# A change to a kernel

A Trainium2 kernel in raw Bass. Each change is traced through the code before it is run; then its result is given, and at the end why.

## The inputs

From the reference program:

~~~python
D_MODEL = 1024
BATCH = 1
SEQ = 1024
DEPTH = 1
D_SSM = 512
SSM_GROUP = 16
N_SSM_GROUPS = D_SSM // SSM_GROUP
SSM_STATE = 64
D_ATTN = D_MODEL - D_SSM
HEAD_DIM = 64
N_Q_HEADS = D_ATTN // HEAD_DIM
N_KV_HEADS = 2
Q_PER_KV = N_Q_HEADS // N_KV_HEADS
KV_DIM = N_KV_HEADS * HEAD_DIM
D_IN = D_SSM + D_ATTN + 2 * KV_DIM
WINDOW = 128
BLOCK = 128
N_BUCKETS = 32
MAX_DISTANCE = 128
D_FF = 2816
CONV_WIDTH = 3
N_MOD = 6
EPS = 1e-6
NEG_INF = -1e30
GRID_W = 64
CTX_LEN = 256
HG_DK = 128
HG_WIDTH = D_MODEL // 2
HG_HEADS = HG_WIDTH // HG_DK
HG_CHUNK = 64
SC_WIDTH = D_MODEL // 4
SC_TAPS = 3
SG_WIDTH = D_MODEL // 4
SG_HEADS = 4
SG_HEAD_DIM = SG_WIDTH // SG_HEADS
SG_CHUNK = 128
MIX_WIDTH = HG_WIDTH + SC_WIDTH + SG_WIDTH
HG_STATE_COLS = 3 * HG_WIDTH
IN_COLS = 5 * HG_WIDTH + 3 * SC_WIDTH + 2 * SG_WIDTH
ALPHA = (2 * DEPTH) ** 0.25
BETA = (8 * DEPTH) ** -0.25
TINY = 1e-30
O_Q = 3 * HG_WIDTH
O_G = 4 * HG_WIDTH
O_SC = 5 * HG_WIDTH
O_SG = O_SC + 3 * SC_WIDTH
def setup_inputs(seed=0):
    out = dict(first_inputs(seed))
    for name, value in second_inputs(seed + 1).items():
        if name != "x":
            out[name + "_2"] = value
    return out
def setup_inputs(seed=0):
    import zlib
    import numpy as np
    out = dict(_drawn_inputs(seed))
    spreads = {}
    factors = {'norm1_w': 3.841,
     'lam_re': 64.0,
     'lam_im': 29.76,
     'log_dt': 35.008,
     'ssm_b_re': 41.672,
     'ssm_b_im': 42.84,
     'ssm_c_re': 43.432,
     'ssm_c_im': 40.272,
     'b_glu': 8.0,
     'q_norm_w': 8.0,
     'k_norm_w': 8.0,
     'sinks': 173.711,
     'out_norm_ssm': 4.94,
     'out_norm_attn': 5.012,
     'norm2_w': 3.887,
     'conv_b': 8.0,
     'ctx_2': 85.911,
     'c_ctx_2': 5.48,
     'hg_norm_g_2': 2.819,
     'sg_ln_g_2': 2.716}
    for name, (base, spread) in spreads.items():
        noise = np.random.default_rng([zlib.crc32(name.encode()), seed]).standard_normal(out[name].shape)
        drawn = base * np.exp(spread * noise) if base else spread * noise
        out[name] = jnp.asarray(drawn.astype(out[name].dtype))
    for name, factor in factors.items():
        out[name] = (out[name] * factor).astype(out[name].dtype)
    return out
~~~

## The kernel

This version passes the check below. Parts that the changes do not touch are left out, as marked.

~~~python
import math
from contextlib import ExitStack
import numpy as np
import concourse.bass as bass
from concourse import mybir
F32 = mybir.dt.float32
BF16 = mybir.dt.bfloat16
I32 = mybir.dt.int32
U32 = mybir.dt.uint32
ALU = mybir.AluOpType
ACT = mybir.ActivationFunctionType
AX = mybir.AxisListType
P = 128
T = 1024
HALF = 512
D = 1024
KD = D // P
EPS = 1e-6
D_SSM, SSM_GROUP, N_GROUPS, SSM_STATE = 512, 16, 32, 64
U_TILES = D_SSM // P
S_TILES = N_GROUPS * SSM_STATE // P
SPU = S_TILES // U_TILES
HEAD_DIM, N_Q, N_KV = 64, 8, 2
D_ATTN = N_Q * HEAD_DIM
A_TILES = D_ATTN // P
KV_DIM = N_KV * HEAD_DIM
D_IN = D_SSM + D_ATTN + 2 * KV_DIM
WINDOW = 128
NB = T // WINDOW
N_BUCKETS, MAX_DISTANCE = 32, 128
NEG_INF = -1e30
D_FF = 2816
FT = D_FF // P
STEP = 8
STEPS = T // STEP
GRID_W = 64
GRID_H = T // GRID_W
CTX = 256
TT = CTX + T
HG_DK, HG_HEADS, HG_WIDTH = 128, 4, 512
SC_WIDTH, SG_WIDTH, SG_HEADS, SG_HD = 256, 256, 4, 64
# ... lines 42 to 48 left out
NCH = TT // CHUNK
# ... lines 50 to 52 left out
    exact = N_BUCKETS // 2
# ... lines 54 to 56 left out
RB = 384
def bucket_selection():
    sel = np.zeros((N_BUCKETS + 1, RB), np.float32)
# ... lines 60 to 80 left out
ARENA = 31400
class Kernel:
    def __init__(self, nc, ins, out, ctx):
        self.nc, self.ins, self.out, self.ctx = nc, ins, out, ctx
# ... lines 85 to 88 left out
        self.ones = self.sb("ones", [P, P])
        self.halves = self.sb("halves", [P, P])
        self.mod1 = self.sb("mod1", [P, 6, KD])
        self.mod2 = self.sb("mod2", [P, 6, KD, 2])
        self.gain = self.sb("gain", [P, 2, KD])
        self.cact = self.sb("cact", [P, 3, KD])
        self.xT = self.sb("xT", [P, KD, T])
        self.hT = self.sb("hT", [P, 2, KD, TT], BF16)
        self.eps = self.sb("eps", [P, 1])
        self.arena = self.sb("arena", [P, ARENA])
        self.sink = self.sb("sink", [P, N_Q])
        self.masks = self.sb("masks", [P, 2, len(LEVELS), P])
# ... lines 101 to 103 left out
        self.ps = ctx.enter_context(nc.psum_tensor("ps", [P, 8, HALF], F32))
        self.x_back, self.x_saved, self.c_in = self.sem("x_back"), self.sem("x_saved"), self.sem("c_in")
# ... lines 106 to 109 left out
    def sem(self, name):
        self.n_sems += 1
        s = self.stage_ctx.enter_context(self.nc.semaphore(f"{name}_{self.n_sems}"))
        self.stage_sems.append(s)
        return s
# ... lines 115 to 125 left out
    def col(self, name, i=0, n=1):
        r = ROW_OF[name] + i
        return self.vec[:, r:r + n]
    def ar(self, at, *shape):
        n = int(np.prod(shape))
        assert at + n <= ARENA, (at, n)
        v = self.arena[:, at:at + n]
        names = "abcd"[:len(shape)]
        if len(shape) == 1:
            return v
        return v.rearrange(f"p ({' '.join(names)}) -> p {' '.join(names)}",
                           **{x: s for x, s in zip(names, shape)})
# ... lines 138 to 147 left out
class WeightStream:
    def __init__(self, k, sources, used, raw_at, split_at, n_k=KD, width=P, n_raw=2, parts=None):
        self.sources, self.used, self.n_k, self.width = sources, used, n_k, width
# ... lines 151 to 157 left out
        self.loaded = [k.sem(f"weights_in{i}") for i in range(n_raw)]
        self.hi_done, self.lo_done = map(k.sem, ("hi_done", "lo_done"))
    def load(self, sp, n):
        r = n % self.n_raw
        if n >= self.n_raw:
            sp.wait_ge(self.lo_done, n - self.n_raw + 1)
        w = self.width // len(self.sources[n])
        for i, piece in enumerate(self.sources[n]):
            sp.dma_start(self.raw[:, r, :, i * w:(i + 1) * w], piece).then_inc(self.loaded[r], 16)
# ... lines 167 to 179 left out
def chained(eng, sem, start=0):
    count = [start]
    def link(instruction):
        count[0] += 1
        instruction.then_inc(sem, 1)
        eng.wait_ge(sem, count[0])
    return link
M_W = N_VT * P + T // P * D
M_BLOCKS = M_W + 2 * KD * D
def stage_load(k):
    nc, ins = k.nc, k.ins
    raw = k.ar(0, N_VT, P)
    x_rows = k.ar(N_VT * P, T // P, D)
    w = k.ar(M_W, 2, KD, D)
    w_src = ins["w_mod"].rearrange("o (k p) (m n) -> m p (o k) n", p=P, m=6)
    w_strips = w.rearrange("p m k (f g r) -> p m k f g r", g=4, r=32)
    blocks = k.ar(M_BLOCKS, 2, KD, 32)
# ... lines 197 to 202 stand in the diff
    mod_rows = [k.ps[:, 2 + m, 0:KD * 32] for m in range(2)]
    def row_view(name, n):
        a = ins[name]
# ... lines 206 to 222 left out
    with nc.Block() as block:
        @block.sync
        def _(sp):
            for t in range(T // P):
                sp.dma_start(x_rows[:, t, :], ins["x"][0, t * P:(t + 1) * P, :]).then_inc(x_in[t // 4], 16)
# ... lines 228 to 233 stand in the diff
            pool.memset(k.ones[:, :], 1.0).then_inc(made, 1)
            pool.memset(k.eps[:, :], EPS).then_inc(made, 1)
            pool.memset(k.halves[:, :], 0.0).then_inc(made, 1)
            pool.wait_ge(made, 4)
            pool.affine_select(out=k.ident[:, :], in_=k.ident[:, :], compare_op=ALU.not_equal, fill=1.0,
                               base=0, pattern=[[-1, P]], channel_multiplier=1).then_inc(made, 1)
            pool.wait_ge(made, 5)
            pool.memset(k.halves[0:64, 0:64], 1.0).then_inc(made, 1)
            pool.memset(k.halves[64:128, 64:128], 1.0).then_inc(made, 1)
        @block.scalar
# ... lines 244 to 254 stand in the diff
            for unit in range(n_units):
                g, f = divmod(unit, KD)
                pe.wait_ge(x_in[g], 16 * 4)
                if unit >= 6:
                    pe.wait_ge(copied, unit - 5)
                for n, t in enumerate(groups[g]):
# ... lines 261 to 272 stand in the diff
                m = i // 4
                pe.wait_ge(w_in[i], 16)
                for kt in range(2 * (i % 4), 2 * (i % 4) + 2):
                    for g in range(4):
                        last = pe.matmul(mod_rows[m][32 * g:32 * g + 1, :], k.cact[:, 0, kt:kt + 1],
# ... lines 278 to 283 stand in the diff
                g, f = divmod(unit, KD)
                dve.wait_ge(turned, unit + 1)
                dve.tensor_copy(k.xT[:, f, g * HALF:(g + 1) * HALF], k.ps[:, 2 + unit % 6, :]).then_inc(copied, 1)
            dve.wait_ge(turned, n_units + 1)
            dve.tensor_copy(k.vec[:, 0:min(N_ROWS, 4 * P)], k.ps[:, 0, 0:min(N_ROWS, 4 * P)]).then_inc(copied, 1)
            dve.tensor_copy(k.vec[:, 4 * P:N_ROWS], k.ps[:, 1, 0:N_ROWS - 4 * P]).then_inc(copied, 1)
            dve.wait_ge(copied, n_units + 2)
# ... lines 291 to 293 left out
            lb = k.col("hg_lb_2", 0, 2 * HG_HEADS)
            dve.tensor_tensor(p_exp, lb, lb, ALU.subtract).then_inc(subtracted, 1)
            dve.wait_ge(exped, 1)
            link(dve.reciprocal(p_sum, p_exp))
# ... lines 298 to 303 stand in the diff
                dve.wait_ge(mod_turned, m + 1)
                dve.tensor_tensor(k.mod1[:, m, :], blocks[:, m, :, 0], k.col("b_mod", m * KD, KD), ALU.add)
class LateModulation:
    def __init__(self, k):
        self.k = k
        w1, w2 = (k.ins[name].rearrange("o (k p) n -> p (o k) n", p=P) for name in ("w_mod", "ada_w_2"))
        self.chunks = [(w1[:, :, c:c + CTX], 1, c // P) for c in range(2 * D, 6 * D, CTX)] + \
                      [(w2[:, :, c:c + CTX], 2, c // P) for c in range(0, 6 * D, CTX)]
        self.w = [scratch_x(k)(2 * i * T, KD, 2, 4, 32) for i in range(3)]
        self.turned = k.ar(L_TURNED, 2, 32)
        self.made, self.taken, self.cleared, self.order = map(k.sem, ("late_made", "late_taken", "late_cleared", "late_order"))
        self.loaded = [k.sem(f"late_loaded{i}") for i in range(3)]
    def rows(self, c):
        return self.k.ps[:, 7 if c < LATE_ATT else 6 + c % 2, 0:CTX // 4]
    def sync(self, sp, chunks):
        for c in chunks:
            if c >= 3:
                sp.wait_ge(self.made, c - 2)
            sp.dma_start(self.w[c % 3].rearrange("p k f g r -> p k (f g r)"), self.chunks[c][0]).then_inc(self.loaded[c % 3], 16)
# ... lines 323 to 326 left out
    def pe(self, pe, chunks):
        for c in chunks:
            _, m, _ = self.chunks[c]
            pe.wait_ge(self.cleared, 1 if c < LATE_ATT else 2)
            pe.wait_ge(self.loaded[c % 3], 16 * (c // 3 + 1))
            same_bank = 1 if c <= LATE_ATT else 2
            if c >= same_bank:
                pe.wait_ge(self.taken, c + 1 - same_bank)
            for kt in range(KD):
                for g in range(4):
                    vectors = self.k.cact[:, 0, kt:kt + 1] if m == 1 else self.k.cact[:, 1:3, kt]
                    last = pe.matmul(self.rows(c)[32 * g:32 * g + m, :], vectors, self.w[c % 3][:, kt, :, g, :],
                                     start=kt == 0, stop=kt == KD - 1, skip_group_check=True)
            last.then_inc(self.made, 1)
# ... lines 341 to 365 left out
class Norm:
    def __init__(self, k, gain_index, src, dst, tiles, width, shift, weight, scale, centre=False, tokens=T, tmp_at=0,
                 split=None, bank=0, sum_banks=None, keep=False, eps=None):
        self.sum_banks = sum_banks or [bank + n for n in range(4)]
        self.k, self.gain_index, self.src, self.dst, self.tiles, self.width = k, gain_index, src, dst, tiles, width
        self.shift, self.weight, self.scale, self.centre, self.split, self.keep = shift, weight, scale, centre, split, keep
        self.halves = [(a, min(a + HALF, tokens)) for a in range(0, tokens, HALF)]
        width_of_half = min(HALF, tokens)
        self.sq = k.ar(tmp_at, 4, width_of_half)
        self.rstd = k.ar(tmp_at + 4 * width_of_half, tokens)
        self.centred_src = src if not centre else (dst or src)
        self.eps = k.eps[:, 0:1] if eps is None else eps
# ... lines 378 to 380 left out
            k.sem, ("sqd", "used", "summed", "normed", "meaned", "centred", "v_ord", "logged", "rooted", "hi_done", "final",
                    "norm_ready"))
    def steps(self, halves=(0, 1)):
        return [(n * self.tiles + t, n, a, b, t) for n, (a, b) in enumerate(self.halves) if n in halves
                for t in range(self.tiles)]
    def sum_bank(self, n):
        a, b = self.halves[n % 2]
        return self.k.ps[:, self.sum_banks[n], 0:b - a]
# ... lines 389 to 406 left out
    def pe_means(self, pe, halves=(0, 1)):
# ... lines 408 to 412 left out
    def pe_sums(self, pe, halves=(0, 1)):
        for n, (a, b) in enumerate(self.halves):
            if n in halves:
                pe.wait_ge(self.used, (n + 1) * self.tiles)
                pe.matmul(self.sum_bank(n), self.k.ones[:, :], self.rstd[:, a:b], start=True, stop=True).then_inc(self.summed, 1)
# ... lines 418 to 422 left out
    def pe(self, pe):
        if self.centre:
            self.pe_means(pe)
        self.pe_sums(pe)
    def act_square(self, act, i, a, b, t):
        if i >= 4:
            act.wait_ge(self.used, i - 3)
        if self.centre:
            act.wait_ge(self.centred, i + 1)
        if self.dst is None and self.split is not None and i == self.tiles:
            act.wait_ge(self.ready, self.tiles)
        act.activation(self.sq[:, i % 4, 0:b - a], self.centred_src(t)[:, a:b], ACT.Square)\
           .then_inc(self.sqd, 1)
    def act_squares(self, act, halves=(0, 1)):
        for i, n, a, b, t in self.steps(halves):
            self.act_square(act, i, a, b, t)
    def act_root(self, act, n, tile_by_tile=False):
        a, b = self.halves[n]
        if tile_by_tile:
            act.wait_ge(self.used, (n + 1) * self.tiles)
        else:
            act.wait_ge(self.summed, n + 1)
        act.activation(self.rstd[:, a:b], self.sum_bank(n), ACT.Ln, bias=self.eps, scale=1.0 / self.width)\
# ... lines 446 to 451 stand in the diff
                continue
            act.wait_ge(self.normed, i + 1)
            dst = self.scaled(i, a, b, t)
            how = dict(func=ACT.Copy) if self.shift is None else dict(func=ACT.Identity, bias=self.shift(t))
            if self.split is not None:
                act.activation(self.split(t, 0)[:, a:b], dst, **how).then_inc(self.hi_done, 1)
            if self.split is None or self.keep:
                act.activation(dst, dst, **how).then_inc(self.final, 1)
    def act_finish(self, act):
        for n in range(len(self.halves)):
            self.act_root(act, n)
        self.act_affine(act)
    def dve_gain(self, dve):
        self.link = link = chained(dve, self.v_ord)
        if self.scale is not None:
            g = self.k.gain[:, self.gain_index, :]
            link(dve.tensor_scalar(g, self.scale[0], 1.0, None, ALU.add))
            if self.scale[1] is not None:
                link(dve.tensor_tensor(g, g, self.scale[1], ALU.mult))
# ... lines 471 to 479 left out
    def dve_stats(self, dve, halves=(0, 1)):
        steps = self.steps(halves)
        lag = 2 if self.centre else 0
        for j in range(len(steps) + lag):
            if self.centre and j < len(steps):
                i, n, a, b, t = steps[j]
                self.dve_centre_tile(dve, i, n, a, b, t)
            if j >= lag:
                i, n, a, b, t = steps[j - lag]
                self.dve_add(dve, i, a, b, t)
    def dve_centre(self, dve):
        self.dve_gain(dve)
        self.dve_stats(dve)
# ... lines 493 to 499 left out
    def dve_split(self, dve, i, n, a, b, t):
# ... lines 501 to 506 left out
        else:
            dve.scalar_tensor_tensor(lo, value, self.shift(t), hi, ALU.add, ALU.subtract).then_inc(self.ready, 1)
    def dve_finish(self, dve, halves=(0, 1), tiles=None):
        steps = [x for x in self.steps(halves) if tiles is None or x[4] in tiles]
        if self.centre:
            dve.wait_ge(self.centred, steps[-1][0] + 1)
        for j in range(len(steps) + 2):
            if j < len(steps):
                self.dve_scale(dve, *steps[j])
            if self.split is not None and j >= 2:
                self.dve_split(dve, *steps[j - 2])
# ... lines 518 to 526 stand in the diff
A_V = A_K + 2 * T
A_BIAS = A_V + NB * KV_DIM
A_ATT = A_BIAS + N_Q * 2 * WINDOW
A_WK = A_ATT
A_STREAM = A_WK + KD * P
A_TAB = A_STREAM + 2 * KD * P + 32
# ... lines 533 to 535 left out
A_H = ARENA - KD * T
L_TURNED = ARENA - CTX // 4
QK_TILES = A_TILES + 1
def stream_units(k, pe, stream, units, rhs, made, read, wait_parts=None):
# ... lines 540 to 581 left out
class SsmParams:
# ... lines 583 to 589 left out
        self.b_bar, self.b_raw = (k.ar(at, 2, S_TILES, SSM_GROUP) for at in (A_BBAR, A_TMP))
        self.tmp = k.ar(A_TMP + 512, 2, S_TILES * SSM_GROUP)
        self.sel, self.ldt = k.ar(A_TMP + 1024, P), k.ar(A_TMP + 1024 + P, S_TILES)
# ... lines 593 to 599 left out
        self.dve, self.link = dve, chained(dve, self.order)
    def product(self, out, a, b, t):
        link, tt = self.link, self.dve.tensor_tensor
# ... lines 603 to 608 left out
    def step_sizes(self, src):
        s, link, ts, tt = self.s, self.link, self.dve.tensor_scalar, self.dve.tensor_tensor
        link(self.dve.tensor_copy(s(self.T1), src))
        exp_steps(self.dve, link, s(self.DT), s(self.T1), s(self.NN), s(self.R))
        link(ts(s(self.LR), self.lam_re, -1e-4, None, ALU.min))
        link(tt(s(self.T1), s(self.DT), s(self.LR), ALU.mult))
        exp_steps(self.dve, link, s(self.MAG), s(self.T1), s(self.NN), s(self.R))
    def angles(self):
        s, link, ts, tt, stt = (self.s, self.link, self.dve.tensor_scalar, self.dve.tensor_tensor,
                                self.dve.scalar_tensor_tensor)
# ... lines 619 to 626 left out
        for dst, first in ((SN, 13), (CS, 14)):
# ... lines 628 to 637 left out
        s, link, tt, power = self.s, self.link, self.dve.tensor_tensor, self.power
# ... lines 639 to 648 left out
    def inputs(self, b_in):
        s, link, ts, tt = self.s, self.link, self.dve.tensor_scalar, self.dve.tensor_tensor
        T1, T2, DEN, FR, FI, AM1, LR = self.T1, self.T2, self.DEN, self.FR, self.FI, self.AM1, self.LR
        aim, lam_im, b_raw, b_bar = self.power[:, 1, 0, :], self.lam_im, self.b_raw, self.b_bar
# ... lines 653 to 676 left out
        link, tt, stt, s = self.link, self.dve.tensor_tensor, self.dve.scalar_tensor_tensor, self.s
# ... lines 678 to 689 left out
    def extend_table(self, i):
        n, tab, shape = 1 << i, self.tab, (P, S_TILES, 1 << i)
        w = self.w[1 + i % 2]
        self.product([tab[:, c, :, n:2 * n] for c in range(2)], [tab[:, c, :, 0:n] for c in range(2)],
                     [x.unsqueeze(2).to_broadcast(shape) for x in w],
                     [self.tab_tmp[:, a, 0:S_TILES * n].rearrange("p (a b) -> p a b", b=n) for a in range(4)])
# ... lines 696 to 702 stand in the diff
    h, xs = k.ar(A_H, KD, T), scratch_x(k)
# ... lines 704 to 711 stand in the diff
    root, var, fix = (xs(2 * T + i * HALF, HALF)[0:64] for i in range(3))
# ... lines 713 to 719 stand in the diff
    rows_dram = k.rows_dram.ap()
    made_q, made_u = k.sem("made_q"), k.sem("made_u")
# ... lines 722 to 734 stand in the diff
            sp.dma_start(table[0:N_BUCKETS, :], ins["rel_bias"]).then_inc(loaded, 16)
            sp.dma_start(sel[0:N_BUCKETS + 1, :], ins["bucket_sel"]).then_inc(loaded, 16)
# ... lines 737 to 763 stand in the diff
            pool.wait_ge(mark_set, 1)
# ... lines 765 to 775 stand in the diff
            pool.affine_select(out=sel_[0:2, :], in_=sel_[0:2, :], compare_op=ALU.is_ge, fill=0.0, base=0,
                               pattern=[[1, P]], channel_multiplier=-64).then_inc(sel_set, 1)
            pool.wait_ge(sel_set, 2)
            pool.affine_select(out=sel_[0:2, :], in_=sel_[0:2, :], compare_op=ALU.is_ge, fill=0.0, base=63,
                               pattern=[[-1, P]], channel_multiplier=64).then_inc(sel_set, 1)
        @block.tensor
        def _(pe):
            def window(n):
                return mark[:, 2 * A_TILES - 2 * n:2 * A_TILES - 2 * n + 32]
            def exact_half(n, p, half):
                for kt in range(KD):
                    if n == 0:
                        pe.wait_ge(norm.final, half * KD + kt + 1)
# ... lines 789 to 797 left out
            def head_sums(n):
                pe.wait_ge(sqd, n + 1)
                for half in range(2):
                    last = pe.matmul(k.ps[32 * half:32 * half + 32, 6, :], window(n),
                                     sq[:, n % 2, half * HALF:(half + 1) * HALF], start=n == 0, stop=n == QK_TILES - 1,
                                     skip_group_check=True)
# ... lines 804 to 815 left out
            def values(i, p, earlier):
                pe.wait_ge(read, earlier)
                for t in range(4):
                    b = 4 * i + t
                    last = split_matmuls(pe, [k.ps[:, 2 * p, t * P:(t + 1) * P]],
                                         lambda s, kt: k.hT[:, s, kt, CTX + b * P:CTX + (b + 1) * P],
                                         lambda s, kt, i: stream.part(U_TILES, s, kt), KD)
                last.then_inc(v_made, 1)
# ... lines 824 to 858 stand in the diff
            exact_unit(4, 1)
            head_sums(2)
            head_sums(3)
# ... lines 862 to 866 left out
            pe.wait_ge(spread_taken, 2)
            roots_to_rows(4, 3)
            pe.wait_ge(read, QK_TILES + 1)
# ... lines 870 to 877 left out
            stream.ready(pe, U_TILES)
            values(0, 1, QK_TILES + 3)
# ... lines 880 to 887 stand in the diff
                if n >= 2:
                    act.wait_ge(summed, n - 1)
                act.activation(sq[:, n % 2, :], qk[n], ACT.Square).then_inc(sqd, 1)
                if n == 1:
                    stream.hi(act, 0)
                    stream.hi(act, 1)
            act.wait_ge(averaged, 1)
            act.activation(root, var, ACT.Ln).then_inc(logged, 1)
            act.wait_ge(logged, 1)
            act.activation(root, root, ACT.Exp, scale=-0.5).then_inc(rooted, 1)
# ... lines 898 to 900 left out
        def _(dve):
# ... lines 902 to 908 left out
                                pair(k, p).rearrange("p (c j) -> p j c", j=STEP)).then_inc(read, 1)
            def scale_rows(i, n, p):
# ... lines 911 to 929 stand in the diff
                if n == 0:
                    params.angles()
                if n == 1:
                    params.powers()
                    stream.lo(dve, 0)
                    stream.lo(dve, 1)
                if n == 2:
                    params.inputs(b_in)
                if n == 3:
                    dve.wait_ge(k.x_saved, 16)
                    params.start_table()
                    for i in range(4):
                        params.extend_table(i)
                if n == 4:
                    params.extend_table(4)
            take_steps(0, 2)
            dve.wait_ge(summed, QK_TILES)
            dve.tensor_scalar(var, k.ps[0:64, 6, :], 1.0 / HEAD_DIM, EPS, ALU.mult, ALU.add).then_inc(averaged, 1)
            dve.wait_ge(rooted, 1)
# ... lines 949 to 969 left out
def stage_attention(k):
    nc, ins = k.nc, k.ins
    q, kk, v = k.ar(A_Q, A_TILES, T), k.ar(A_K, 2, T), k.ar(A_V, NB, KV_DIM)
    bias = k.ar(A_BIAS, N_KV, 4, 2 * WINDOW)
# ... lines 974 to 978 left out
    scale = HEAD_DIM ** -0.5
# ... lines 980 to 982 left out
    (scored, scores_read, maxed, exped, summed, turned, turned_read, mixed, mixed_read, v_ord, cleared) = map(
        k.sem, ("scored", "scores_read", "maxed", "exped", "summed", "turned", "turned_read", "mixed", "mixed_read", "v_ord",
                "cleared"))
    def keys(n):
        return (0, WINDOW) if n == 0 else ((n - 1) * WINDOW, 2 * WINDOW)
    with nc.Block() as block:
# ... lines 989 to 1003 left out
        def _(pe):
            def scores(i):
                n, g = units[i]
                k0, nk = keys(n)
                if i >= 2:
                    pe.wait_ge(scores_read, i - 1)
                for t in range(2):
                    for j in range(2):
                        rows = slice(64 * j, 64 * j + 64)
# ... lines 1013 to 1016 left out
            def turn(i):
                nk = keys(units[i][0])[1]
# ... lines 1019 to 1027 left out
            def mix(i):
                n, g = units[i]
                k0, nk = keys(n)
# ... lines 1031 to 1057 left out
        def _(act):
            def exponentials(i):
                nk, small = keys(units[i][0])[1], small_of[:, i % 4]
                act.wait_ge(maxed, i + 1)
                for s in range(4):
                    act.activation(probs[:, i % 2, s, 0:nk], probs[:, i % 2, s, 0:nk], ACT.Exp,
                                   bias=small[:, 1, s:s + 1], accum_out=small[:, 2, s:s + 1])
                act.activation(small[:, 4, :], small[:, 3, :], ACT.Exp).then_inc(exped, 1)
            exponentials(0)
            for i, (n, g) in enumerate(units):
                nk = keys(n)[1]
# ... lines 1069 to 1079 left out
        def _(dve):
            link = chained(dve, v_ord)
            def logits_of(i):
                (n, g), small = units[i], small_of[:, i % 4]
                nk = keys(n)[1]
                x = probs[:, i % 2, :, 0:nk]
                src = k.ps[:, 2 * (i % 2):2 * (i % 2) + 2, :].rearrange("p b (t n) -> p (b t) n", t=2)[:, :, 0:nk]
                sink = k.sink[:, 4 * g:4 * g + 4].rearrange("p (t j) -> p j t", j=2)
                four = lambda x: x.rearrange("p (j t) -> p j t", j=2)
                dve.wait_ge(scored, i + 1)
                if i >= 2:
# ... lines 1091 to 1097 stand in the diff
                dve.tensor_tensor(four(small[:, 3, :]), sink, four(small[:, 0, :]), ALU.subtract)
                link(dve.tensor_scalar(small[:, 1, :], small[:, 0, :], -1.0, None, ALU.mult))
                dve.sem_inc(maxed, 1)
            def shares_of(i):
# ... lines 1102 to 1104 left out
                dve.reciprocal(small[:, 6, :], small[:, 5, :]).then_inc(summed, 1)
# ... lines 1106 to 1139 left out
def stage_ssm(k):
# ... lines 1141 to 1143 left out
    params = SsmParams(k)
# ... lines 1145 to 1165 left out
    half = lambda g: slice(64 * g, 64 * g + 64)
    late_at = lambda q, first, end: range(LATE_ATT + 4 + 5 * q + first, LATE_ATT + 4 + 5 * q + end)
    with nc.Block() as block:
# ... lines 1169 to 1179 left out
        def _(pe):
            def chunk_states(q):
                if q >= 1:
                    pe.wait_ge(rotated, q)
                for c in range(2):
                    for j in range(STEP):
                        for r in range(SPU):
                            rows = slice(H2 * r, H2 * r + H2)
# ... lines 1188 to 1354 left out
    nc, ins = k.nc, k.ins
# ... lines 1356 to 1359 left out
    src = ins["w_glu"].rearrange("o (k p) n -> p (o k) n", p=P)
    stream = WeightStream(k, [[src[:, :, n * P:(n + 1) * P]] for n in range(U_TILES)], made,
                          A_WG + 2 * U_TILES * D_SSM + U_TILES * T, A_WG, n_k=U_TILES)
# ... lines 1363 to 1392 left out
F_S = F_G + FT * T
F_C = F_S + 4 * KD * P
# ... lines 1395 to 1399 left out
        self.src = k.ins[name].rearrange("o (k p) (u n) -> u p (o k) n", p=P, n=P)
        self.raw = k.ar(raw_at, 2, KD, P)
        self.w = k.ar(parts_at, KD * KD * P).bitcast(BF16).rearrange("p (u s k n) -> p u s k n", u=KD, s=2, k=KD)
        self.loaded = [k.sem(f"out_loaded{i}") for i in range(2)]
# ... lines 1404 to 1417 left out
    def unit(self, pe, half, n, before=None):
# ... lines 1419 to 1435 left out
        self.src = k.ins[w_name].rearrange("o (a b p) (m n) -> m b p (o a) n", p=P, b=2, n=P)
        self.loaded, self.hi, self.lo, self.made, self.read = map(
            k.sem, ("down_loaded", "down_hi", "down_lo", "down_made", "down_read"))
# ... lines 1439 to 1454 left out
    def unit(self, pe, u, before=None):
        half = u // KD
# ... lines 1457 to 1463 left out
        half, n = divmod(u, KD)
# ... lines 1465 to 1469 left out
        src = k.ins["w_in_2"].rearrange("o (k p) n -> p (o k) n", p=P)
        self.src = [src[:, :, c:c + P] for c in columns]
# ... lines 1472 to 1475 left out
        self.loaded = [k.sem(f"short_in{n}") for n in range(len(columns))]
        self.hi_done, self.lo_done = map(k.sem, ("short_hi", "short_lo"))
    def load(self, sp, n):
        sp.dma_start(self.raw[n], self.src[n]).then_inc(self.loaded[n], 16)
# ... lines 1480 to 1492 left out
        self.src = k.ins[w_name].rearrange("o (k p) (s j n) -> j s p (o k) n", p=P, s=2, n=P)
        self.loaded, self.hi, self.lo, self.made, self.centre, self.conved, self.acted, self.g_hi, self.done = (
            [k.sem(f"{name}{b}") for b in range(2)] for name in
            ("loaded", "hi", "lo", "made", "centre", "conved", "acted", "g_hi", "done"))
# ... lines 1497 to 1511 left out
    def part(self, pe, b, half, s, before=None):
        return split_matmuls(pe, [self.k.ps[:, 4 * b + 2 * s + half, :]], lambda part, kt: self.w[:, b, s, part, kt, :],
                             lambda part, kt, _: self.k.hT[:, part, kt, half * HALF:(half + 1) * HALF], KD, before=before)
    def pe(self, pe, wait_parts, after_first):
        self.pe_first_half(pe, wait_parts, lambda b, s: after_first() if b == s == 0 else None)
        self.pe_rest(pe, wait_parts)
# ... lines 1518 to 1605 left out
    bias = k.col("conv_b", 0, 2 * FT).rearrange("p (s j) -> p s j", s=2)
# ... lines 1607 to 1611 left out
    v_ord, base, conved = sems
# ... lines 1613 to 1635 left out
    v_ord, base, conved = sems
    out = c[0].rearrange("p (r c) -> p r c", c=GRID_W)
    src = p[0].rearrange("p (r c) -> p r c", c=GRID_W)
# ... lines 1639 to 1666 left out
    nc, ins = k.nc, k.ins
# ... lines 1668 to 1672 left out
    norm = Norm(k, 0, lambda t: k.xT[:, t, :], lambda t: k.ar(0, KD, T)[:, t, :], KD, D,
                shift=lambda t: k.mod1[:, 3, t:t + 1], weight=lambda t: k.gain[:, 0, t:t + 1],
                scale=(k.mod1[:, 4, :], k.col("norm2_w", 0, KD)), tmp_at=F_C, split=lambda t, s: k.hT[:, s, t, 0:T],
                sum_banks=(6, 7))
# ... lines 1677 to 2286 left out
            def squares(h):
                act.wait_ge(o_made, 2 * h + 2)
                act.activation(root, o_ps, ACT.Square).then_inc(sq_done, 1)
# ... lines 2290 to 2771 left out
~~~

## The check

Each version is built for the chip and then run in the instruction-level simulator with its race detector on. The run must end, and the outputs must be finite and agree with the reference within bounds. A version can fail by a data race, a semaphore race, a deadlock, NaN or inf, wrong values, a read of memory that it has not written, or a refusal by the build. The simulator fills memory that was never written with NaN and refuses most reads of bytes that still belong to an earlier tile.

## Change 1, to the kernel above

~~~diff
--- before.py
+++ after.py
@@ -197,6 +197,8 @@
     rows_in, made, turned, copied, silu_c, cleared, mod_made, mod_turned, v_ord, exped, subtracted = map(k.sem, (
         "rows_in", "made", "turned", "copied", "silu_c", "cleared", "mod_made", "mod_turned", "v_ord", "exped", "subtracted"))
     p_exp, p_sum = (k.ar(M_BLOCKS + 2 * KD * 32 + 2 * HG_HEADS * i, 2 * HG_HEADS) for i in range(2))
+    k.norm1 = norm = norm1(k)
+    k.exact_in = [k.sem(f"exact_in{n}") for n in range(QK_TILES)]
     x_in = [k.sem(f"x_in{g}") for g in range(2)]
     w_in = [k.sem(f"w_in{i}") for i in range(8)]
     n_units = 2 * KD
@@ -228,6 +230,12 @@
             for i in range(8):
                 m, kt = i // 4, 2 * (i % 4)
                 sp.dma_start(w[:, m, kt:kt + 2, :], w_src[m][:, kt:kt + 2, :]).then_inc(w_in[i], 16)
+            sp.wait_ge(turned, n_units + 1)
+            for n in range(QK_TILES):
+                if n == A_TILES:
+                    sp.wait_ge(mod_made, 1)
+                weights, source = exact_weights(k, n)
+                sp.dma_start(weights, source).then_inc(k.exact_in[n], 16)
         @block.gpsimd
         def _(pool):
             pool.memset(k.ident[:, :], 0.0).then_inc(made, 1)
@@ -244,11 +252,18 @@
         def _(act):
             for dst, src in loads:
                 act.dma_start(dst, src).then_inc(rows_in, 16)
+            def squares(first, end):
+                for i, n, a, b, t in norm.steps()[first:end]:
+                    act.wait_ge(copied, i + 1)
+                    norm.act_square(act, i, a, b, t)
+            squares(0, KD)
             act.wait_ge(copied, n_units + 2)
             act.activation(k.cact[:, :, :], k.vec[:, 0:3 * KD].rearrange("p (c f) -> p c f", c=3),
                            ACT.Silu).then_inc(silu_c, 1)
             act.wait_ge(subtracted, 1)
             act.activation(p_exp, p_exp, ACT.Exp).then_inc(exped, 1)
+            squares(KD, 2 * KD)
+            norm.act_roots(act)
         @block.tensor
         def _(pe):
             pe.wait_ge(made, 7)
@@ -261,12 +276,22 @@
                     last = pe.transpose(k.ps[:, 2 + unit % 6, n * P:(n + 1) * P],
                                         x_rows[:, t, f * P:(f + 1) * P], k.ident[:, :])
                 last.then_inc(turned, 1)
+            def square_sums(tiles):
+                for i, n, a, b, t in norm.steps((0,)):
+                    if t in tiles:
+                        pe.wait_ge(norm.sqd, i + 1)
+                        pe.matmul(norm.sum_bank(n), k.ones[:, :], norm.sq[:, i % 4, :], start=t == 0, stop=t == KD - 1,
+                                  skip_group_check=True).then_inc(norm.used, 1)
+            pe.wait_ge(copied, n_units - 3)
+            square_sums(range(0, 4))
             pe.wait_ge(rows_in, 16 * len(loads))
             for v in range(N_VT):
                 n = min(P, N_ROWS - v * P)
                 last = pe.transpose(k.ps[:, v // 4, (v % 4) * P:(v % 4) * P + n],
                                     raw[0:n, v, :], k.ident[0:n, 0:n])
             last.then_inc(turned, 1)
+            square_sums(range(4, KD))
+            pe.sem_inc(norm.summed, 1)
             pe.wait_ge(silu_c, 1)
             pe.wait_ge(cleared, 2)
             for i in range(8):
@@ -278,6 +303,8 @@
                                          w_strips[:, m, kt, :, g, :], start=kt == 0, stop=kt == KD - 1, skip_group_check=True)
                 if i % 4 == 3:
                     last.then_inc(mod_made, 1)
+                if i == 5:
+                    norm.pe_sums(pe, (1,))
         @block.vector
         def _(dve):
             for unit in range(n_units):
@@ -298,6 +325,8 @@
             link(dve.tensor_tensor(p_exp, p_exp, p_sum, ALU.mult))
             link(dve.tensor_tensor(k.lower[:, :], p_exp, p_exp, ALU.subtract))
             link(dve.tensor_scalar(k.one_less[:, :], k.lower[:, :], -1.0, 1.0, ALU.mult, ALU.add))
+            dve.wait_ge(norm.summed, 1)
+            norm.dve_stats(dve, (1,))
             for m in range(2):
                 dve.wait_ge(mod_made, m + 1)
                 dve.transpose(blocks[:, m].rearrange("p f r -> p (f r)"), mod_rows[m]).then_inc(mod_turned, 1)
@@ -446,6 +475,14 @@
            .then_inc(self.logged, 1)
         act.wait_ge(self.logged, n + 1)
         act.activation(self.rstd[:, a:b], self.rstd[:, a:b], ACT.Exp, scale=-0.5).then_inc(self.rooted, 1)
+    def act_roots(self, act):
+        for n, (a, b) in enumerate(self.halves):
+            act.wait_ge(self.summed, n + 1)
+            act.activation(self.rstd[:, a:b], self.sum_bank(n), ACT.Ln, bias=self.eps, scale=1.0 / self.width)\
+               .then_inc(self.logged, 1)
+        for n, (a, b) in enumerate(self.halves):
+            act.wait_ge(self.logged, n + 1)
+            act.activation(self.rstd[:, a:b], self.rstd[:, a:b], ACT.Exp, scale=-0.5).then_inc(self.rooted, 1)
     def act_affine(self, act, halves=(0, 1), tiles=None):
         for i, n, a, b, t in self.steps(halves):
             if tiles is not None and t not in tiles:
@@ -518,9 +555,15 @@
     def wait_parts(self, pe, half, t):
         pe.wait_ge(self.ready, half * self.tiles + t + 1)
 def norm1(k):
-    return Norm(k, 0, lambda t: k.xT[:, t, :], lambda t: k.ar(A_H, KD, T)[:, t, :], KD, D,
-               shift=lambda t: k.mod1[:, 0, t:t + 1], weight=lambda t: k.gain[:, 0, t:t + 1],
-               scale=(k.mod1[:, 1, :], k.col("norm1_w", 0, KD)), tmp_at=A_Q, keep=True, split=lambda t, s: k.hT[:, s, t, CTX:TT])
+    norm = Norm(k, 0, lambda t: k.xT[:, t, :], lambda t: k.ar(A_H, KD, T)[:, t, :], KD, D,
+                shift=lambda t: k.mod1[:, 0, t:t + 1], weight=lambda t: k.gain[:, 0, t:t + 1],
+                scale=(k.mod1[:, 1, :], k.col("norm1_w", 0, KD)), tmp_at=M_BLOCKS + 2 * KD * 32 + 4 * HG_HEADS, keep=True,
+                split=lambda t, s: k.hT[:, s, t, CTX:TT], sum_banks=(6, 7))
+    norm.rstd = k.masks[:, :, :, :].rearrange("p a b c -> p (a b c)")[:, 0:T]
+    return norm
+def exact_weights(k, n):
+    weights = k.ar(A_U, A_TILES, KD, P)[:, n] if n < A_TILES else k.ar(A_WK, KD, P)
+    return weights, k.ins["w_in"].rearrange("o (k p) n -> p (o k) n", p=P)[:, :, D_SSM + n * P:D_SSM + (n + 1) * P]
 A_U = 0
 A_Q = A_U + U_TILES * T
 A_K = A_Q + A_TILES * T
@@ -696,7 +739,7 @@
         if 2 * n < STEPS:
             self.square(3 + i)
 def stage_project(k):
-    norm = norm1(k)
+    norm = k.norm1
     nc, ins = k.nc, k.ins
     u, q, kk = k.ar(A_U, U_TILES, T), k.ar(A_Q, A_TILES, T), k.ar(A_K, 2, T)
     v = k.ar(A_V, NB, KV_DIM)
@@ -704,8 +747,7 @@
     params = SsmParams(k)
     w_src = ins["w_in"].rearrange("o (k p) n -> p (o k) n", p=P)
     k_at = D_SSM + D_ATTN
-    exact = [k.ar(A_U, A_TILES, KD, P)[:, n] for n in range(A_TILES)] + [k.ar(A_WK, KD, P)]
-    exact_src = [w_src[:, :, D_SSM + n * P:D_SSM + (n + 1) * P] for n in range(QK_TILES)]
+    exact = [exact_weights(k, n)[0] for n in range(QK_TILES)]
     qk = [q[:, n, :] for n in range(A_TILES)] + [kk[:, 0, :]]
     qk_weight = ["q_norm_w"] * A_TILES + ["k_norm_w"]
     sq = xs(0, 2, T)
@@ -713,7 +755,6 @@
     bias = k.ar(A_BIAS, N_Q, 2 * WINDOW)
     table, sel, rows = k.ar(A_TAB, N_Q), k.ar(A_TAB + 8, RB), k.ar(A_TAB + 8 + RB, RB)
     sink_row = k.ar(A_TAB + 8 + 2 * RB, N_Q)
-    mirrored, flip = k.ar(A_TAB + 16 + 2 * RB, N_Q, 2 * WINDOW), k.ar(A_TAB + 16 + 2 * RB + N_Q * 2 * WINDOW, P)
     mark = k.ar(A_TMP + 1168, 2 * QK_TILES + 32)
     unmark = k.ar(A_V, QK_TILES * P)[0:64]
     k.rows_dram = nc.dram_tensor("bias_rows", (N_Q, RB), F32)
@@ -722,13 +763,13 @@
     stream = WeightStream(k, [[w_src[:, :, n * P:(n + 1) * P]] for n in range(U_TILES)] + [[w_src[:, :, k_at + KV_DIM:D_IN]]],
                           made_u, A_STREAM, None,
                           parts=k.hT[:, :, :, 0:CTX].rearrange("p s k (r n) -> p r s k n", r=2))
-    (loaded, ones_set, bias_made, copied, stored, flip_set, fetched, biased, mark_set, unmark_made, unmark_taken, ldt_in,
+    (loaded, ones_set, bias_made, copied, stored, fetched, mark_set, unmark_made, unmark_taken, ldt_in,
      sel_set, spread, spread_taken, b_in, read, sqd, summed, averaged, logged, rooted, v_ord, root_ready, spread_back, scaled,
      swapped, v_made) = map(k.sem, (
-         "loaded", "ones_set", "bias_made", "copied", "stored", "flip_set", "fetched", "biased", "mark_set", "unmark_made",
+         "loaded", "ones_set", "bias_made", "copied", "stored", "fetched", "mark_set", "unmark_made",
          "unmark_taken", "ldt_in", "sel_set", "spread", "spread_taken", "b_in", "read", "sqd", "summed", "averaged", "logged",
          "rooted", "v_ord", "root_ready", "spread_back", "scaled", "swapped", "v_made"))
-    exact_in = [k.sem(f"exact_in{n}") for n in range(QK_TILES)]
+    exact_in = k.exact_in
     with nc.Block() as block:
         @block.sync
         def _(sp):
@@ -737,27 +778,28 @@
             sp.dma_start(sink_row[0:1, :], ins["sinks"]).then_inc(loaded, 16)
             sp.dma_start(params.ldt[0:2, :], ins["log_dt"].rearrange("o (t k) -> (o k) t", k=2),
                          allow_slow_non_contiguous=True).then_inc(ldt_in, 16)
+            sp.dma_start(k.x_kept, k.xT[:, :, :]).then_inc(k.x_saved, 16)
+            for c, name in enumerate(("ssm_b_re", "ssm_b_im")):
+                for g in range(2):
+                    sp.dma_start(params.b_raw[64 * g:64 * g + 64, c],
+                                 ins[name].rearrange("o (t k) p h -> (o k) p t h", k=2)[g]).then_inc(b_in, 16)
+            stream.load(sp, 0)
+            stream.load(sp, 1)
             sp.wait_ge(copied, 1)
             sp.dma_start(rows_dram, rows[0:N_Q, :]).then_inc(stored, 16)
             sp.wait_ge(stored, 16)
             for g in range(N_KV):
                 for j in range(2):
                     for t in range(2):
-                        window = bass.AP(k.rows_dram, (4 * g + 2 * t + j) * RB, [[1, P], [1, 2 * WINDOW]])
-                        sp.dma_start(mirrored[:, 4 * g + 2 * j + t, :], window).then_inc(fetched, 16)
-            for n in range(QK_TILES):
-                sp.dma_start(exact[n], exact_src[n]).then_inc(exact_in[n], 16)
-            sp.dma_start(k.x_kept, k.xT[:, :, :]).then_inc(k.x_saved, 16)
-            for c, name in enumerate(("ssm_b_re", "ssm_b_im")):
-                for g in range(2):
-                    sp.dma_start(params.b_raw[64 * g:64 * g + 64, c],
-                                 ins[name].rearrange("o (t k) p h -> (o k) p t h", k=2)[g]).then_inc(b_in, 16)
-            for n in range(U_TILES + 1):
+                        window = bass.AP(k.rows_dram, (4 * g + 2 * t + j) * RB + 1, [[1, P], [1, 2 * WINDOW]])
+                        sp.dma_start(bias[:, 4 * g + 2 * j + t, :], window).then_inc(fetched, 16)
+            for n in range(2, U_TILES + 1):
                 stream.load(sp, n)
             sp.wait_ge(scaled, 1)
             sp.dma_start(kk[64:128, 1, :], kk[0:64, 0, :]).then_inc(swapped, 16)
             sp.dma_start(kk[0:64, 1, :], kk[64:128, 0, :]).then_inc(swapped, 16)
             sp.wait_ge(swapped, 32)
+            sp.wait_ge(fetched, 16 * N_Q)
         @block.gpsimd
         def _(pool):
             pool.memset(mark, 0.0).then_inc(mark_set, 1)
@@ -765,11 +807,6 @@
             pool.memset(mark[0:64, 2 * A_TILES:2 * A_TILES + 1], 1.0).then_inc(mark_set, 1)
             pool.memset(mark[64:128, 2 * A_TILES + 1:2 * A_TILES + 2], 1.0).then_inc(mark_set, 1)
             pool.wait_ge(mark_set, 3)
-            pool.memset(flip, 0.0).then_inc(flip_set, 1)
-            pool.wait_ge(flip_set, 1)
-            pool.affine_select(out=flip, in_=flip, compare_op=ALU.not_equal, fill=1.0, base=1 - P,
-                               pattern=[[1, P]], channel_multiplier=1).then_inc(flip_set, 1)
-            pool.wait_ge(flip_set, 2)
             sel_ = params.sel
             pool.memset(sel_[:, :], 1.0).then_inc(sel_set, 1)
             pool.wait_ge(sel_set, 1)
@@ -824,35 +861,31 @@
             pe.wait_ge(mark_set, 3)
             for n in range(QK_TILES):
                 for half in range(2):
-                    last = pe.matmul(k.ps[32 * half:32 * half + 32, 2 + n // 4, (n % 4) * P:(n % 4 + 1) * P], window(n),
+                    last = pe.matmul(k.ps[32 * half:32 * half + 32, 6 + n // 4, (n % 4) * P:(n % 4 + 1) * P], window(n),
                                      k.ident[:, :], start=True, stop=True, skip_group_check=True)
             last.then_inc(unmark_made, 1)
-            pe.wait_ge(loaded, 48)
-            pe.wait_ge(ones_set, 1)
-            pe.matmul(k.ps[0:N_Q, 6, 0:RB], table[0:N_BUCKETS + 1, :], sel[0:N_BUCKETS + 1, :],
-                      start=True, stop=True).then_inc(bias_made, 1)
-            pe.matmul(k.ps[:, 7, 0:N_Q], k.ones[0:1, :], sink_row[0:1, :], start=True, stop=True).then_inc(bias_made, 1)
-            norm.pe(pe)
-            pe.wait_ge(ldt_in, 16)
-            pe.wait_ge(sel_set, 3)
-            pe.wait_ge(spread_taken, 1)
-            pe.matmul(k.ps[:, 7, N_Q:N_Q + S_TILES], params.sel[0:2, :], params.ldt[0:2, :], start=True, stop=True,
-                      skip_group_check=True).then_inc(spread, 1)
-            pe.wait_ge(flip_set, 2)
-            pe.wait_ge(unmark_taken, 1)
-            pe.wait_ge(fetched, 16 * N_Q)
-            for n in range(4):
-                last = pe.matmul(k.ps[:, 2 + n, :], flip, mirrored[:, 2 * n:2 * n + 2, :].rearrange("p a b -> p (a b)"),
-                                 start=True, stop=True)
-            last.then_inc(bias_made, 1)
+            def small_products():
+                pe.wait_ge(loaded, 48)
+                pe.wait_ge(ones_set, 1)
+                pe.matmul(k.ps[0:N_Q, 7, P:P + RB], table[0:N_BUCKETS + 1, :], sel[0:N_BUCKETS + 1, :],
+                          start=True, stop=True, skip_group_check=True).then_inc(bias_made, 1)
+                pe.matmul(k.ps[:, 5, 0:N_Q], k.ones[0:1, :], sink_row[0:1, :], start=True, stop=True,
+                          skip_group_check=True).then_inc(bias_made, 1)
+                pe.wait_ge(ldt_in, 16)
+                pe.wait_ge(sel_set, 3)
+                pe.matmul(k.ps[:, 5, N_Q:N_Q + S_TILES], params.sel[0:2, :], params.ldt[0:2, :], start=True, stop=True,
+                          skip_group_check=True).then_inc(spread, 1)
             for half in range(2):
                 for n in range(3):
                     if half == 0:
                         pe.wait_ge(exact_in[n], 16)
-                        if n == 1:
-                            pe.wait_ge(biased, 1)
+                    if (half, n) == (1, 2):
+                        pe.wait_ge(spread_taken, 2)
                     exact_half(n, n, half)
+                    if (half, n) == (0, 0):
+                        small_products()
             pe.wait_ge(copied, 1)
+            pe.wait_ge(unmark_taken, 1)
             head_sums(0)
             exact_unit(3, 0)
             head_sums(1)
@@ -880,8 +913,7 @@
             values(1, 0, QK_TILES + 4)
         @block.scalar
         def _(act):
-            norm.act_squares(act)
-            norm.act_finish(act)
+            norm.act_affine(act)
             act.wait_ge(k.x_saved, 16)
             for n in range(QK_TILES):
                 act.wait_ge(read, n + 1)
@@ -911,19 +943,16 @@
                 dve.wait_ge(spread_back, i + 1)
                 dve.scalar_tensor_tensor(qk[n], qk[n], k.col(qk_weight[n]), pair(k, p), ALU.mult, ALU.mult).then_inc(scaled, 1)
             dve.memset(table[N_BUCKETS:N_BUCKETS + 1, :], 1.0).then_inc(ones_set, 1)
-            norm.dve_centre(dve)
+            norm.dve_gain(dve)
+            norm.dve_finish(dve)
             dve.wait_ge(unmark_made, 1)
-            dve.tensor_copy(unmark, k.ps[0:64, 2:4, :].rearrange("p b n -> p (b n)")[:, 0:QK_TILES * P]).then_inc(unmark_taken, 1)
-            dve.wait_ge(bias_made, 1)
-            dve.tensor_copy(rows[0:N_Q, :], k.ps[0:N_Q, 6, 0:RB]).then_inc(copied, 1)
             dve.wait_ge(bias_made, 2)
-            dve.tensor_copy(k.sink[:, :], k.ps[:, 7, 0:N_Q]).then_inc(spread_taken, 1)
-            dve.wait_ge(bias_made, 3)
-            dve.tensor_copy(bias.rearrange("p a b -> p (a b)"), k.ps[:, 2:6, :].rearrange("p b n -> p (b n)")).then_inc(biased, 1)
-            norm.dve_finish(dve)
             dve.wait_ge(spread, 1)
-            params.step_sizes(k.ps[:, 7, N_Q:N_Q + S_TILES])
+            dve.tensor_copy(rows[0:N_Q, :], k.ps[0:N_Q, 7, P:P + RB][:, ::-1]).then_inc(copied, 1)
+            dve.tensor_copy(k.sink[:, :], k.ps[:, 5, 0:N_Q]).then_inc(spread_taken, 1)
+            params.step_sizes(k.ps[:, 5, N_Q:N_Q + S_TILES])
             dve.sem_inc(spread_taken, 1)
+            dve.tensor_copy(unmark, k.ps[0:64, 6:8, :].rearrange("p b n -> p (b n)")[:, 0:QK_TILES * P]).then_inc(unmark_taken, 1)
             for n in range(QK_TILES):
                 dve.wait_ge(made_q, n + 1)
                 take(n, qk[n])
@@ -1091,7 +1120,7 @@
                     dve.wait_ge(turned, 2 * (i - 1))
                 if i >= 4:
                     dve.wait_ge(mixed, i - 3)
-                link(dve.scalar_tensor_tensor(x, src, scale, bias[:, g, :, 2 * WINDOW - nk:2 * WINDOW], ALU.mult, ALU.add))
+                link(dve.scalar_tensor_tensor(x, src, scale, bias[:, g, :, 0:nk][:, :, ::-1], ALU.mult, ALU.add))
                 dve.sem_inc(scores_read, 1)
                 link(dve.tensor_reduce(small[:, 0, :], x, AX.X, ALU.max))
                 link(dve.tensor_tensor(four(small[:, 0, :]), four(small[:, 0, :]), sink, ALU.max))
~~~

### Trace

1. The diff, hunk by hunk.
- `stage_load` builds `norm1(k)` and five `exact_in` semaphores.
- Its sync queue loads the exact weights.
- Its scalar queue gains `squares` and `act_roots`. Its tensor queue gains `square_sums`, `pe.sem_inc(norm.summed, 1)` and `pe_sums`. Its vector queue gains `dve_stats(dve, (1,))`.
- `norm1` moves its scratch to `M_BLOCKS + 2 * KD * 32 + 4 * HG_HEADS`, its `rstd` to `k.masks`, and its sums to banks 6 and 7.
- `stage_project` drops `flip`, `mirrored`, `biased` and the statistics. DMA now fills `bias` directly. Small products move to banks 5 and 7, and `unmark` to banks 6 and 7.
- Attention reads `bias` reversed.

2. Does the new scratch overlap live data? `p_exp` and `p_sum` take 8 words each, so `4 * HG_HEADS` = 16 clears both. With N_VT from 5 to 8, `M_BLOCKS` is 25216 to 25600. `sq` starts 528 words later and takes 2048; the initial `rstd` view ends at most at 29200, under 31400. The space is free.

3. Do the early weight loads overwrite live bytes? Tiles 0 to 3 cover words 0 to 4095, which hold `raw` and part of `x_rows`. `sp.wait_ge(turned, n_units + 1)` is 17, met by the last raw transpose, after all x transposes. The fifth tile goes to `A_WK`. A_V = 10240, A_BIAS = 11264 and A_ATT = 13312, so it covers 13312 to 14335, inside the m = 0 half of `w`. The wait on `mod_made` 1 follows all m = 0 matmuls, which waited on the `w` loads. This closes.

4. Does anything discard `exact_in` or the norm semaphores between the stages? The stage-clearing lines are left out. `x_saved` is made in `__init__` by the same `k.sem` and used in `stage_project`, so that lifetime appears to span both stages.

5. PSUM in `stage_load`. Unit u uses bank 2 + u % 6: bank 6 takes units 4 and 10, bank 7 takes 5 and 11. `pe.wait_ge(copied, n_units - 3)` is 13, so units 0 to 12 are copied. Bank 6 then accumulates t = 0 to 7 with start only at t = 0. The raw transposes between use banks 0 and 1, and modulation uses 2 and 3. No other matmul clears bank 6's bits.

6. The square ring. Square 0 waits `copied` 1. Square 4 waits `used` 1, from the first sum; square 7 waits `used` 4. PE reaches the first four sums after all x transposes, which need vector copies, the `x_in` loads and `made` 7. Sums 4 to 7 wait `sqd` 5 to 8. Scalar then waits `copied` 18, which needs `turned` 17, issued before those sums. Squares 8 to 15 wait `used` 5 to 12: PE supplies 8, vector the rest. `pe_sums` waits 16 = 8 + 8. Modulation units 0 to 5 need nothing from it. No cycle.

7. Two engines increment `used`. Can vector increments stand in for PE ones? Vector waits `norm.summed` 1, raised by `pe.sem_inc` after sum 7. The Trainium skill's PSUM page warns that a sequencer-only increment can fire after dispatch and before matmul completion. If so, square 9's `used` 6 could be 5 from PE plus 1 from vector, a semaphore race. In time the margin is large: vector's first add needs `sqd` 10, after Silu, the `subtracted` and `exped` exchange and two squares. Whether `sem_inc` is such an instruction is not printed. The wait on `summed` does put the vector increments behind PE's program order. This stays open as the main risk.

8. The roots. `act_roots` reads bank 6 after `summed` 1, and scalar has by then waited `used` 12. Bank 7 is read after `summed` 2, carried by the matmul itself. Each Exp waits its own `logged` count. `eps` reaches scalar through `made` 7, PE, `turned` and `copied`.

9. `dve_stats` now precedes `dve_gain`, which sets `self.link`. The body of `dve_add` is left out; a use of `self.link` there would fail the build. It increments `used`, which can order its own chain. The length of `LEVELS` is also left out; `masks` must hold 1024 words. Nothing printed in these two blocks writes `masks` other than as `rstd`.

10. PSUM in `stage_project`. `unmark` takes bank 6 and columns 0 to 127 of bank 7; the bias product takes columns 128 to 511 of bank 7. A later start clears bits, not data, and neither accumulates further. Sink and steps share bank 5 in columns 0 to 7 and 8 to 23. Assuming `exact_half` uses bank 2p + half (its body is left out), bank 5 is first reused at (1, 2), which waits `spread_taken` 2, after the sink copy and the linked `step_sizes`. `head_sums(0)` writes bank 6 after `unmark_taken` 1. Vector reads banks 5 and 7 only after `bias_made` 2 and `spread` 1, so no concurrent use appears.

11. Progress there. PE's first `exact_half` waits `norm.final` and `exact_in`. `final` comes from scalar after `normed`, and vector issues `dve_finish` before it waits on small products. Small products wait DMAs, `ones_set` and `sel_set`. Sync loads stream units 0 and 1 before `copied`, and unit 2 needs `lo_done` from vector at n = 1, which does not need the later sync loads. The removed waits on `flip_set` and `biased` went with their increments. No cycle.

12. Is the reversed bias equal? Before, the flip gave bias[q, j] = rows[127 - q + j], used from j = 256 - nk. Now stored rows are R[r] = rows[383 - r], and bias[q, j] = R[1 + q + j] = rows[382 - q - j]. Reading j = nk - 1 - c gives rows[383 - nk - q + c]. For nk = 256 that is rows[127 - q + c]; for nk = 128, rows[255 - q + c]. Both match. The largest offset is 1 + 127 + 255 = 383, inside RB. The head order 4g + 2j + t is unchanged, and `fetched` 128 equals eight DMAs. Negative unit steps are accepted access patterns for VectorE.

13. Is `xT` overwritten early? The save moves earlier but only reads; scalar still waits `x_saved` and `read` before writing scratch there.

14. Weighing. Layout, banks, counts and bias algebra close on the printed lines. The riskiest access is the shared `used` count guarding `sq`, held by `dve.wait_ge(norm.summed, 1)` behind `pe.sem_inc`. If the detector lets that increment outrun the matmul, a semaphore race is first. The next risk is the unseen `dve_add`. The forecast is a pass, with moderate confidence.

Verdict before the run: it passes the check (chance of passing: 62 in 100).

### Result

The version failed with a semaphore race.

~~~text
SemaphoreRace: Activation (I-153) waits for semaphore $123 used_24 >= 7, which can be met by PE (I-290) (incremented it to 7) and also by DVE (I-422) (incremented it to 10): on hardware the wait may pass after either.
~~~

## Trying a fix

Step 7 found it: Activation's wait for `used` >= 7 counts PE's seventh increment, while DVE's increment to 10 follows only `pe.sem_inc(norm.summed, 1)`, which does not prove the matmuls complete. DVE must start adding only after PE's eight `used` increments; its own wait on `used` supplies that.

~~~diff
--- before.py
+++ after.py
@@ -326,5 +326,5 @@
             link(dve.tensor_tensor(k.lower[:, :], p_exp, p_exp, ALU.subtract))
             link(dve.tensor_scalar(k.one_less[:, :], k.lower[:, :], -1.0, 1.0, ALU.mult, ALU.add))
-            dve.wait_ge(norm.summed, 1)
+            dve.wait_ge(norm.used, KD)
             norm.dve_stats(dve, (1,))
             for m in range(2):
~~~

`KD` is 8, exactly PE's share of `used`, so DVE's increments 9 to 16 follow every PE increment that an Activation wait counts. Sums 4 to 7 need only `sqd` 8, which needs no later DVE work, so no cycle arises. The root of bank 6 stays behind `used` 12 on Activation and `summed` 2 stays behind `used` 16. The remaining risk is a second fault in `stage_project` or a left-out line that this race hid. Chance of passing: 77 in 100.

The patched version failed with a data race.

~~~text
RaceCondition: Single-core race (core 0)
WRITE(arena) without proper synchronization with prior op READ(arena) that updates stored_61 to 16, but this WRITE only waited on stored_61 >= 0. The prior op is SDMA packets on HWDGE queue of SP (qSPDynamicHW) engines 0,1,2,3,4,5,6,7 (#32 on engine 0).
Prior Instruction I-480 :  SP DMACopy wait:S[copied_60]>=1 out=[dt.float32@bias_rows_set:[[384, 8], [1, 384]]] in=[dt.float32@arena_set+16808:[[31400, 8], [1, 384]]] queue=qSPDynamicHW mode=Copy oob_is_err=True cce_op=AluOpType.bypass single_packet=False ant_dge_precooked=True  update:S[stored_61]+=16
Current Instruction I-1470 : DVE Memset wait:S[ssm_order_50]>=115 out=[dt.float32@arena_set+16416:[[31400, 128], [128, 16]]] mode=Const constant=1065353216  update:S[ssm_order_50]++1
~~~

### A second try, on top of the first

The `used` race is gone; another fault that it hid now shows. SP's copy I-480 reads `rows` at words 16808 to 17191 on 8 partitions and raises `stored_61` to 16. DVE memset I-1470, likely in `params.start_table()`, writes 1.0 at 16416 + 128j for 16 values of j; j = 4 and 5 give 16928 and 17056, inside `rows`. Before the change the copy led DVE through `stored`, `fetched`, PE's third `bias_made` and DVE's wait for it. Change 1 fills `bias` by DMA, drops `dve.wait_ge(bias_made, 3)` and issues the exact weight loads, the `x_kept` save and the `b_in` loads ahead of the store, so DVE knows only `copied`, which precedes the read. DVE needs the full `stored` count before the table starts; a wait at n == 3, beside `x_saved`, orders every later table write too. The sel, table and sink products are already covered by `bias_made` 2.

~~~diff
--- before.py
+++ after.py
@@ -967,4 +967,5 @@
                 if n == 3:
                     dve.wait_ge(k.x_saved, 16)
+                    dve.wait_ge(stored, 16)
                     params.start_table()
                     for i in range(4):
~~~

`stored` receives one increment of 16, when the copy of `rows` has finished, so the memset and the later table writes follow the read. SP issues that copy after `copied` 1, which DVE raises long before n == 3, and stream loads 0 and 1 ahead of it wait for nothing, so no cycle arises. The new `bias` DMAs write words 11264 to 13311, away from the table. What remains is a later fault in the reversed bias or in a left-out line. Chance of passing: 80 in 100.

The patched version passed the check.

The runs confirm that both reported races are gone and the patched version passes; it was not run on a chip. Both waits cure their faults by adding completion order. "DVE's increment to 10 follows only" is too narrow: it likely also follows square 9. "Sums 4 to 7 need only `sqd` 8" omits `rows_in`. No printed place needs another mend.

## Why change 1 failed

`norm.used` has two writers. By the count's rule, an increment that a wait for at least a count does not count is safe when it is ordered after the wait, or after the increments that the wait counted. Two writers alone are no fault. Here the detector finds vector's increment to 10 ordered after neither the wait for 7 nor PE's increment to 7. Before the change vector gathered the squares of both halves through `norm.dve_centre(dve)`, so `used` likely had one writer.

The second fault breaks another rule: an engine's write must be ordered after the full completion of a DMA that reads the same bytes, and vector's own `copied` comes before that read begins. The chain from the store through the `fetched` transfers had protected `rows`.

On a chip it is unclear. The PSUM page says an increment on a sequencer instruction can fire with matmuls in flight, and lists sem ops among them, though no page names `sem_inc`; not run.

The trace in hindsight. Step 7 asked the right question and then left it. It set out the mixed count ("5 from PE plus 1 from vector"), weighed it with "the margin is large" and let `summed` stand "behind PE's program order". The page it cited says a sequencer increment waits for dispatch, not completion, so program order could not close it, and time spent on Silu orders nothing. Step 14 should therefore have forecast a semaphore race. The message names the wait for 7, so square 10, where the step used square 9.

Step 6's "PE supplies 8, vector the rest" counted totals and not whose increments arrive. Step 8 leaned on "waited `used` 12" as proof that bank 6 was complete. In the patched version vector starts after PE's eight, so the count does show it.

Step 11 checked the removed waits only for progress and not for the order they carried. It should have asked what still put vector behind the store of `rows` before `params.start_table()`. No printed vector wait did. The second run shows that the words of a vector memset overlap `rows`. That the memset stands in `params.start_table()` is inferred, since its lines are left out; the passing run agrees with it.

To carry over. When a change makes a second engine increment a semaphore, check for each wait for at least a count that every increment it does not count is ordered after that wait, or after the completion of the work whose increments it counts. A bare `sem_inc` after matmuls, or a margin in time, does not show that. When a wait is removed, check which reads it had kept ahead of later writes, not only whether the queues still advance.
